# A change to a kernel

A Trainium2 kernel in Tile. Each change is traced through the code before it is run; then its result is given, and at the end why.

## The inputs

From the reference program:

~~~python
D_MODEL = 1024
BATCH = 1
SEQ = 512
DEPTH = 1
BRANCH_WIDTH = D_MODEL
N_BRANCH = 3
EPS = 1e-6
NEG_INF = -1e30
FORCED = 1e4
LRU_WIDTH = BRANCH_WIDTH
LRU_BLOCKS = 8
LRU_BLOCK = LRU_WIDTH // LRU_BLOCKS
CONV_WIDTH = 4
LRU_C = 8.0
NSA_HEADS = 16
NSA_KV_HEADS = 4
NSA_GROUP = NSA_HEADS // NSA_KV_HEADS
NSA_HEAD_DIM = BRANCH_WIDTH // NSA_HEADS
NSA_WIDTH = NSA_HEADS * NSA_HEAD_DIM
CMP_BLOCK = 32
CMP_STRIDE = 16
CMP_HIDDEN = 256
SLC_BLOCK = 64
SLC_TOP_N = 8
SLC_Q_BLOCK = 64
WINDOW = 256
Q_BLOCK = 128
GLA_HEADS = 4
GLA_KEY_WIDTH = D_MODEL // 2
GLA_VALUE_WIDTH = BRANCH_WIDTH
GLA_DK = GLA_KEY_WIDTH // GLA_HEADS
GLA_DV = GLA_VALUE_WIDTH // GLA_HEADS
GLA_GATE_RANK = 16
GLA_TAU = 16.0
GLA_CHUNK = 32
REL_BUCKETS = 32
REL_MAX_EXACT = 16
REL_MAX_DIST = 128
D_FF = -(-8 * D_MODEL // (3 * 256)) * 256
IN_WIDTH = sum(IN_SIZES)
DEPTH_2 = 2
N_MIXERS = 2
SSD_D_INNER = 2 * D_MODEL
SSD_HEAD_DIM = 64
SSD_N_HEADS = SSD_D_INNER // SSD_HEAD_DIM
SSD_N_GROUPS = 4
def setup_inputs(seed=0):
    out = dict(first_inputs(seed))
    for name, value in second_inputs(seed + 1).items():
        if name != "x":
            out[name + "_2"] = value
    return out
def setup_inputs(seed=0):
    import zlib
    import numpy as np
    out = dict(_drawn_inputs(seed))
    spreads = {}
    factors = {'lru_b_gates': 8.0,
     'ssd_conv_b_2': 8.0,
     'ssd_d_2': 8.0,
     'ssd_norm_w_2': 8.0,
     'moe_b_router_group_2': 8.0,
     'moe_b_router_expert_2': 7.078}
    for name, (base, spread) in spreads.items():
        noise = np.random.default_rng([zlib.crc32(name.encode()), seed]).standard_normal(out[name].shape)
        drawn = base * np.exp(spread * noise) if base else spread * noise
        out[name] = jnp.asarray(drawn.astype(out[name].dtype))
    for name, factor in factors.items():
        out[name] = (out[name] * factor).astype(out[name].dtype)
    return out
~~~

## The kernel

This version passes the check below. Parts that the changes do not touch are left out, as marked.

~~~python
import math
from contextlib import ExitStack
import numpy as np
import concourse.bass as bass
import concourse.tile as tile
from concourse import mybir
F = mybir.dt.float32
R = mybir.dt.float32r
BF = mybir.dt.bfloat16
I32 = mybir.dt.int32
U32 = mybir.dt.uint32
AF = mybir.ActivationFunctionType
OP = mybir.AluOpType
# ... lines 14 to 44 left out
    def tile(self, shape, dtype, **kw):
        n = int(np.prod(shape[1:]))
        v = self.t[:shape[0], self.at:self.at + n]
        self.at += n
        return v if len(shape) == 2 else v.rearrange("p (a b) -> p a b", b=shape[-1])
# ... lines 50 to 112 left out
class Base:
# ... lines 114 to 160 left out
    def split(self, raw, hi, lo):
        nc = self.nc
        nc.scalar.activation(hi, raw, AF.Copy)
        nc.vector.tensor_tensor(lo, raw, hi, op=OP.subtract)
# ... lines 165 to 171 left out
    def piece(self, segs, r0, kn):
# ... lines 173 to 175 left out
        for j, half in enumerate(self.wslot().half):
# ... lines 177 to 187 left out
            (self.second if j else nc.vector).tensor_tensor(lo[:, :, :o], t[:, :, :o], h, op=OP.subtract)
# ... lines 189 to 257 left out
    def split2(self, halves):
# ... lines 259 to 261 left out
        for j, (t, lo) in enumerate(halves):
            h = hi[:, 4 * j:4 * j + 4, :t.shape[2]]
            if self.late > 0:
                nc.scalar.activation(h, t, AF.Identity, bias=self.zero)
            else:
                nc.scalar.activation(h, t, AF.Copy)
            (nc.gpsimd if j or self.late > 0 else nc.vector).tensor_tensor(lo, t, h, op=OP.subtract)
# ... lines 269 to 310 left out
    def rsqrt(self, pool, ss, scale, eps, name, r=None):
        n = ss.shape[1]
        v = pool.tile([128, n], F, name=name + "v")
        self.nc.vector.tensor_scalar(v, ss, scale, eps, op0=OP.mult, op1=OP.add)
# ... lines 315 to 317 left out
    def softplus(self, pool, out, y, n, name):
# ... lines 319 to 322 left out
        nc.scalar.activation(z, ab, AF.Exp, scale=-1.0)
# ... lines 324 to 345 left out
    def transpose_split(self, src, hi, lo, t, res=False):
        nc = self.nc
        c = slice(128 * t, 128 * t + 128)
        for h in range(2):
# ... lines 350 to 358 left out
            nc.vector.tensor_tensor(L, v, H, op=OP.subtract)
class Block1:
# ... lines 361 to 405 left out
    def lru(self, hT, yd, side):
# ... lines 407 to 412 left out
        def conv(n, j, T, ps):
# ... lines 414 to 419 left out
            nc.scalar.activation(xc, ps, AF.Identity, bias=self.v_cb[:, n:n + 1], scale=cw(3))
            for w in (2, 1, 0):
                nc.vector.scalar_tensor_tensor(xc, xp[:, w:w + 512], cw(w), xc, op0=OP.mult, op1=OP.add)
            def gates():
                th = []
                for g in range(2):
# ... lines 426 to 428 left out
                    nc.scalar.activation(h, pg, AF.Tanh, bias=self.hbg[:, g * 8 + n:g * 8 + n + 1], scale=0.5)
                    th.append(h)
                t = t4[:, j]
                nc.scalar.activation(t, th[0], AF.Tanh, bias=self.m2sp[:, n:n + 1], scale=self.m2sp[:, n:n + 1])
                e = q.tile([128, 512], F, name="e")
                nc.scalar.activation(e, th[0], AF.Exp, bias=self.m4sp[:, n:n + 1], scale=self.m4sp[:, n:n + 1])
                r0 = q.tile([128, 512], F, name="r0", tag="r0")
                nc.vector.tensor_scalar(r0, e, 0.5, 0.5, op0=OP.mult, op1=OP.add)
                nc.vector.scalar_tensor_tensor(e, t, 1.0, r0, op0=OP.subtract, op1=OP.mult)
# ... lines 438 to 443 left out
        def gate(j, T, ps):
            v = T[3][:, j]
            nc.scalar.activation(v, ps, AF.Copy)
            def gelu():
# ... lines 448 to 450 left out
                nc.scalar.activation(s, s, AF.Tanh, scale=0.044715 * math.sqrt(2.0 / math.pi))
                nc.vector.scalar_tensor_tensor(v, s, 1.0, v, op0=OP.add, op1=OP.mult)
            later.append(gelu)
        def tail(n, T):
            t4, a4, u4, g4 = T
            nc.scalar.activation(t4, t4, AF.Sqrt, scale=-0.25)
# ... lines 457 to 491 left out
    def nsa_tables(self, st, q):
# ... lines 493 to 499 left out
        self.cb = p.tile([128, 16, 56], F, name="cb")
# ... lines 501 to 507 left out
        nc.vector.tensor_tensor(tb, tb, t31, op=OP.subtract)
# ... lines 509 to 512 left out
        nc.gpsimd.memset(self.cb[:, :, 0:15], 0.0)
        nc.gpsimd.memset(self.cb[:, :, 31:56], BIG)
        nc.vector.tensor_tensor(self.cb[:, :, 15:31], ps[:, :256].rearrange("p (c h) -> p h c", h=16),
                                self.cc("cmask")[:, None, :].to_broadcast([128, 16, 16]), op=OP.add)
    def nsa_skew(self):
# ... lines 518 to 522 left out
        nc.vector.tensor_copy(tb.rearrange("p (u h) -> p u h", h=16), self.ntb[:, None, :].to_broadcast([32, 8, 16]))
# ... lines 524 to 528 left out
        for u in range(8):
            nc.sync.dma_start(self.skew[:, 16 * u:16 * u + 16], rv[16 * u:16 * u + 16][:, None, :].to_broadcast([16, 16, 384]))
# ... lines 531 to 561 left out
    def cmp_hidden(self, ty):
# ... lines 563 to 567 left out
        for m in range(2):
# ... lines 569 to 576 left out
            s = q.tile([128, 124], F, name="cs")
# ... lines 578 to 580 left out
            nc.scalar.activation(s, s, AF.Tanh, scale=math.sqrt(2.0 / math.pi))
# ... lines 582 to 587 left out
    def cmp_out(self, ty):
# ... lines 589 to 591 left out
        if ty == 0:
# ... lines 593 to 599 left out
            for e in range(2):
                r = slice(64 * e, 64 * e + 64)
                nc.scalar.activation(self.kcH[r], z, AF.Copy)
                nc.vector.tensor_tensor(self.kcL[r, e::2], z[:, e::2], self.kcH[0:64, e::2], op=OP.subtract)
        else:
# ... lines 605 to 614 left out
            nc.vector.tensor_tensor(zl, z, zh, op=OP.subtract)
# ... lines 616 to 619 left out
    def nsa_q(self, g, x):
# ... lines 621 to 623 left out
        def ev(j, ps):
            for h in range(2):
                s = ps[64 * h:64 * h + 64]
                hi = Q[H, 2 * j + h]
                nc.scalar.activation(hi, s, AF.Copy, scale=0.125)
                nc.vector.scalar_tensor_tensor(Q[L, 2 * j + h], s, 0.125, hi, op0=OP.mult, op1=OP.subtract)
        yield from self.g_fm2([(self.a["w_in"][0], 2048 + 256 * g, 256)], x, ev)
    def nsa_kv(self, hf, x):
# ... lines 632 to 638 left out
        def ev_k(j, ps):
            for g in range(2):
# ... lines 641 to 644 left out
                nc.vector.tensor_tensor(KL[r, j], s, KH[r, j], op=OP.subtract)
                nc.scalar.activation(KH[64 - 64 * g:128 - 64 * g, j], s, AF.Copy)
        def ev_v(t, ps):
            v = ps[:, 0:256].rearrange("p (y g d) -> p y g d", y=2, g=2)
            for g in range(2):
                V = self.nV[2 * hf + g]
                nc.scalar.activation(V[:, t, :, 0:64], v[:, :, g], AF.Copy)
                nc.vector.tensor_tensor(V[:, t, :, 64:128], v[:, :, g], V[:, t, :, 0:64], op=OP.subtract)
        yield from self.g_fm2([(w_in, 3584 + o, 128), (w_in, 4096 + o, 128)], x, ev_k)
        yield from self.g_tm2([(w_in, 3840 + o, 128), (w_in, 4352 + o, 128)], x, ev_v)
    def nsa_gates(self, x):
        nc, w_in = self.nc, self.a["w_in"][0]
        def ev(j, ps):
            gt = self.cq.tile([48, 512], F, name="gt")
            nc.scalar.activation(gt, ps[0:48], AF.Tanh, scale=0.5)
# ... lines 660 to 671 left out
    def nsa_cmp(self, g):
        nc, sp = self.nc, self.nsp
        Q = self.nQ[g]
        pc = self.mm("pc", "lg")
        pcv = pc.rearrange("p (b h c) -> p b h c", b=4, h=4)
# ... lines 677 to 683 left out
        for b in range(4):
            nc.vector.tensor_tensor(C[:, b], pcv[:, b], self.cb[:, 4 * g:4 * g + 4, 24 - 8 * b:56 - 8 * b], op=OP.add)
# ... lines 686 to 688 left out
        nc.vector.tensor_tensor(Cf, Cf, m[:, :, None].to_broadcast([128, 16, 32]), op=OP.subtract)
        nc.scalar.activation(Cf, Cf, AF.Exp)
# ... lines 691 to 695 left out
        nc.vector.tensor_tensor(lv, lv, self.cc("cvalid")[:, :, None].to_broadcast([128, 4, 4]), op=OP.mult)
        nc.gpsimd.tensor_tensor(Cf, Cf, l[:, :, None].to_broadcast([128, 16, 32]), op=OP.mult)
        return C
    def nsa_a(self, g, b, ty, out):
# ... lines 700 to 712 left out
        for h in range(4):
# ... lines 714 to 723 left out
            nc.vector.tensor_tensor_reduce(out=s, in0=ps[:, at:at + n], in1=self.ring[h][:, o:o + n], scale=1.0,
                                           scalar=-3.0e38, op0=OP.add, op1=OP.max, accum_out=M[:, h:h + 1])
            S.append(s)
            if h % 2:
                m = slice(h - 1, h + 1)
                nc.vector.tensor_scalar(M[:, m], M[:, m], -1.0, None, op0=OP.mult)
                for i in (h - 1, h):
                    nc.scalar.activation(S[i], S[i], AF.Exp, bias=M[:, i:i + 1], accum_out=L[:, i:i + 1])
# ... lines 732 to 785 left out
    def nsa(self, x, yd, fills):
# ... lines 787 to 790 left out
        bias = self.in_slot("nsa_bias", 5, [128, 4, 256], F, 10240)
# ... lines 792 to 795 left out
        for n, (g, b, ty) in enumerate(steps):
# ... lines 797 to 802 left out
            if n < 31:
                if n % 8 == 1 and g < 3:
                    self.nsa_bias(g + 1, lambda h: bias[:, h])
                if n % 8 == 7:
                    fill.flush()
                    for h in range(4):
                        (nc.scalar.copy if h % 2 else nc.gpsimd.tensor_copy)(self.ring[h][:, 256:512], bias[:, h])
# ... lines 810 to 837 left out
    def gla_project(self, h, x, p):
# ... lines 839 to 843 left out
        def ev_qk(j, ps):
            nc.scalar.activation(qk[:, j], ps, AF.Copy, scale=(128.0 ** -0.5, 1.0)[j])
        def ev_v(t, ps):
            nc.scalar.activation(v[:, t], ps[:, :256], AF.Copy)
        def ev_og(t, ps):
            o = og[:, t]
            nc.scalar.activation(o, ps[:, :256], AF.Tanh, scale=0.5)
# ... lines 851 to 854 left out
    def gla_head(self, h, yd):
# ... lines 856 to 862 left out
        nc.scalar.activation(la, pg, AF.Abs, bias=self.v_ba[:, h:h + 1])
        nc.scalar.activation(la, la, AF.Exp, scale=-1.0)
        nc.scalar.activation(la, la, AF.Ln, bias=1.0)
        m = q.tile([128, 512], F, name="lm")
        nc.vector.tensor_scalar(m, pg, self.v_ba[:, h:h + 1], 0.0, op0=OP.add, op1=OP.min)
        nc.vector.tensor_tensor(la, m, la, op=OP.subtract)
# ... lines 869 to 883 left out
        nc.vector.tensor_tensor(kE.rearrange("p (n i) -> p n i", i=32), ge[:, :, None].to_broadcast([128, 16, 32]),
                                Gc, op=OP.subtract)
        nc.scalar.activation(kE, kE, AF.Exp, scale=1.0 / 16.0)
        nc.vector.tensor_tensor(kE, kE, qk[:, 1], op=OP.mult)
        yield
        nc.gpsimd.tensor_tensor(kD.rearrange("p (n i) -> p n i", i=128),
                                ge[:, 3:16:4][:, :, None].to_broadcast([128, 4, 128]),
                                G.rearrange("p (n i) -> p n i", i=128), op=OP.subtract)
        at = self.mm("at", "lg")
        for c in range(4):
            E = self.E[c % 2]
            for m_ in range(4):
                i = 4 * c + m_
                nc.scalar.activation(E[:, m_, 32 * m_:], G[:, 128 * c + 32 * m_:128 * c + 128], AF.Exp,
                                     scale=1.0 / 16.0, bias=gn[:, i:i + 1])
            qv = q.tile([128, 4, 128], F, name="qv")
            nc.vector.tensor_tensor(qv, E, qk[:, 0, 128 * c:128 * c + 128][:, None, :].to_broadcast([128, 4, 128]),
# ... lines 901 to 906 left out
            if c == 0:
                nc.scalar.activation(kD, kD, AF.Exp, scale=1.0 / 16.0)
                nc.gpsimd.tensor_tensor(kD, kD, qk[:, 1], op=OP.mult)
                nc.scalar.activation(qG, G, AF.Exp, scale=1.0 / 16.0)
                nc.gpsimd.tensor_tensor(qG, qG, qk[:, 0], op=OP.mult)
                eg = q.tile([128, 4], F, name="eg")
                nc.scalar.activation(eg, ge[:, 3:16:4], AF.Exp, scale=1.0 / 16.0)
        aT = q.tile([128, 4, 128], F, name="aT")
        nc.vector.tensor_tensor(aT, at.rearrange("p (c q) -> p c q", c=4),
                                self.cc("le")[:, None, :].to_broadcast([128, 4, 128]), op=OP.mult)
# ... lines 917 to 967 left out
    def merge_gates(self, hT, b, p, th, lin, cols, keep=None):
        nc = self.nc
        for c in range(1024 // cols):
            def ev(j, ps):
                t = p.tile([128, 512], F, name="mth", bufs=2 if keep else 8)
                nc.scalar.activation(t, ps, AF.Tanh, scale=0.5)
# ... lines 974 to 979 left out
    def merge_branch(self, b, yd, acc, p, th, mh):
# ... lines 981 to 987 left out
        for c in range(2):
            def ev(j, ps):
# ... lines 990 to 996 left out
                if b == 2:
                    hi, lo = mh[0][:, 4 * c + j], mh[1][:, 4 * c + j]
                    nc.scalar.activation(hi, o, AF.Copy, scale=0.5)
                    nc.vector.scalar_tensor_tensor(lo, o, 0.5, hi, op0=OP.mult, op1=OP.subtract)
# ... lines 1001 to 1035 left out
    def ffn(self, hT, x1):
# ... lines 1037 to 1039 left out
        with ExitStack() as s2:
# ... lines 1041 to 1044 left out
            for part, (c0, c1) in enumerate(((0, 6), (6, 11))):
                H = {}
                for c in range(c0, c1):
                    sg = [None] * 2
                    def ev(j, ps):
                        if j < 2:
                            sg[j] = p.tile([128, 512], F, name="sg", bufs=4)
                            nc.scalar.activation(sg[j], ps, AF.Tanh, scale=0.5)
                            nc.vector.scalar_tensor_tensor(sg[j], sg[j], 1.0, ps, op0=OP.add, op1=OP.mult)
                        else:
# ... lines 1055 to 1058 left out
                            nc.scalar.activation(hi, t, AF.Copy, scale=0.5)
                            nc.vector.scalar_tensor_tensor(lo, t, 0.5, hi, op0=OP.mult, op1=OP.subtract)
# ... lines 1061 to 1131 left out
                        self.ntp = self.pool(s3, "nsat", bufs=2)
                        self.nsp = self.pool(s3, "nsas", side="right")
                        proj = self.gla_project(0, x, gh)
                        self.nsa(x, yd[1], [
                            ([self.nsa_q(2, x)], 4),
                            ([self.nsa_kv(1, x)], 8),
                            ([self.nsa_q(3, x), part(proj, 4)], 8),
                            ([proj], 8)])
                    self.order = range(5)
                    sr.close()
                    gh = [gh, self.pool(s2, "glah1", bufs=1)]
                    self.gp2 = self.pool(s2, "gla2", bufs=1)
                    self.gp3 = self.pool(s2, "gla3", bufs=2)
                    self.gla_setup(self.gp2)
                    tp = self.pool(sr, "mth", side="right")
                    rest = self.gla(x, yd[2], lambda h: self.gla_project(h, x, gh[h % 2]),
                                    self.merge_gates(hT, 1, tp, th, self.g_fm2, 256))
                    rest.flush()
                sb.close()
                self.banks(s1, mm=4)
                with ExitStack() as s2:
                    mp = self.pool(s2, "mrg1")
                    mh = [mp.tile([128, 8, 512], R, name=f"mh{i}") for i in range(2)]
                    with ExitStack() as s3:
                        p = self.pool(s3, "mrg2", bufs=1)
                        acc = p.tile([128, 8, 512], F, name="macc")
                        for b in (1, 0, 2):
                            if b == 0:
                                th = [tp.tile([128, 512], F, name="mth", bufs=8) for _ in range(8)]
                                for j, t in enumerate(th):
                                    nc.sync.dma_start(t, td[j])
                            elif b == 2:
                                th = []
                                for _ in self.merge_gates(hT, b, tp, th, self.g_fm, 512):
                                    pass
                            self.merge_branch(b, yd[b], acc, p, th, mh)
                    sr.close()
                    self.xres = self.pool(st, "xres", side="right")
                    x1 = self.xres.tile([128, 4, D], F, name="x1")
                    self.x = x1
                    self.moe_setup()
                    self.block1_out(mh, x1, hT)
                self.ffn(hT, x1)
class Block2:
    ALPHA = 4.0 ** 0.25
    def ln_stats(self, p, x, t, sums, j, out=(None, None)):
        nc = self.nc
        nm = p.tile([128, 1], F, name="lnm", bufs=4) if out[0] is None else out[0]
        nc.vector.tensor_tensor(nm, sums[:, 0:1], sums[:, 1:2], op=OP.add)
        nc.vector.tensor_scalar(nm, nm, -1.0 / D, None, op0=OP.mult)
        ss = p.tile([128, 1], F, name="lnss", bufs=4)
        nc.scalar.activation(j, x[:, t], AF.Square, bias=nm, accum_out=ss)
        return nm, self.rsqrt(p, ss, 1.0 / D, 1e-5, "ln", out[1])
    def ln_apply(self, x, t, stats, g, b, y):
        nc = self.nc
        nm, r = stats
        nc.vector.scalar_tensor_tensor(y, x[:, t], nm, g, op0=OP.add, op1=OP.mult)
        nc.vector.scalar_tensor_tensor(x[:, t], y, r, b, op0=OP.mult, op1=OP.add)
    def bc_row(self, t, ap):
        self.nc.sync.dma_start(t, bass.AP(tensor=ap.tensor, offset=ap.offset, ap=[[0, 128], [1, t.shape[1]]]))
    def ssd(self, x):
        nc, a, tc = self.nc, self.a, self.tc
        w = a["ssd_w_in_2"][0]
        with ExitStack() as st:
            self.banks(st, mm=4)
            xT = self.stage_in("xTs")
            q = self.pool(st, "ssd2", bufs=2)
            p = self.pool(st, "ssd3")
            s1 = st.enter_context(ExitStack())
            q1 = self.pool(s1, "ssd1", bufs=2)
            for t in range(4):
                self.transpose_split(x[:, t], xT[0], xT[1], t)
            hw = self.load_cols(p, [a["ssd_conv_w_2"][0].rearrange("w (k p) -> (w k) p", p=128),
                                    a["ssd_conv_b_2"].rearrange("a (k p) -> (a k) p", p=128)],
                                q1.tile([128, 128], F, name="cbm"), "vec2")
            nc.vector.tensor_scalar(hw, hw, 0.5, None, op0=OP.mult)
            dtb = self.row(p, a["ssd_dt_bias_2"][0], 32, "dtb")
            ar = self.row(p, a["ssd_a_log_2"][0], 32, "alog")
            dr = self.row(p, a["ssd_d_2"][0], 32, "dskip")
            nc.scalar.activation(ar, ar, AF.Exp)
# ... lines 1212 to 1218 stand in the diff
            def ev_dt(j, ps):
                z = Scratch(q.tile([128, 2048], F, name="dtz", tag="xsT"))
                r = z.tile([32, 512], F)
                nc.scalar.activation(r, ps[:32], AF.Copy)
                pt = self.tp()
                for c in range(4):
                    nc.tensor.transpose(pt[:, 32 * c:32 * c + 32], r[:, 128 * c:128 * c + 128], self.ident[:32, :32])
                y = z.tile([128, 4, 32], F)
                nc.vector.tensor_tensor(y, pt[:, :128].rearrange("p (c e) -> p c e", c=4),
                                        dtb[:, None, :].to_broadcast([128, 4, 32]), op=OP.add)
                fl = lambda v: v.rearrange("p c e -> p (c e)")
                self.softplus(z, fl(dt_), fl(y), 128, "dts")
                da = z.tile([128, 4, 32], F)
                nc.vector.scalar_tensor_tensor(da, dt_, -1.0, ar[:, None, :].to_broadcast([128, 4, 32]),
                                               op0=OP.mult, op1=OP.mult)
# ... lines 1234 to 1243 stand in the diff
                    nc.tensor.matmul(pr[:32, 128 * c:128 * c + 128], lhsT=da[:, c], rhs=self.cc("le"),
                                     start=True, stop=True)
                nc.vector.tensor_copy(r, pr[:32])
                nc.sync.dma_start(csd, r)
            self.lin_fm([(w, 5120, 32)], xx, ev_dt)
            def conv(n, ps, out):
                xp = q1.tile([128, 515], F, name="xp")
                nc.gpsimd.memset(xp[:, :3], 0.0)
                nc.scalar.activation(xp[:, 3:], ps, AF.Copy)
                cw = lambda i: hw[:, i * 24 + n:i * 24 + n + 1]
                xc = q1.tile([128, 512], F, name="xc")
                nc.scalar.activation(xc, ps, AF.Identity, bias=hw[:, 96 + n:97 + n], scale=cw(3))
                for i in (2, 1, 0):
                    nc.vector.scalar_tensor_tensor(xc, xp[:, i:i + 512], cw(i), xc, op0=OP.mult, op1=OP.add)
                nc.scalar.activation(xp[:, :512], xc, AF.Tanh)
                nc.vector.scalar_tensor_tensor(out, xp[:, :512], 1.0, xc, op0=OP.add, op1=OP.mult)
            sums = p.tile([128, 4, 2], F, name="lnsum")
            B = [None] * 5
            bc = lambda v: v[:, :, None].to_broadcast([128, 8, 64])
            e8 = lambda v: v.rearrange("p (e d) -> p e d", e=8)
            def project(g):
                xsT = q.tile([128, 4, 512], F, name="xsT", tag="xsT")
                BT = q1.tile([128, 512], F, name="BT")
                CT = q1.tile([128, 512], F, name="CT")
                Bt = q1.tile([128, 4, 128], F, name="Bt")
                B[g] = xsT, BT, CT, Bt
                def ev_bc(j, ps):
                    conv(16 + 4 * j + g, ps, (BT, CT)[j])
                def ev_x(j, ps):
                    conv(4 * g + j, ps, xsT[:, j])
                yield from self.g_fm([(w, 4096 + 128 * g, 128), (w, 4608 + 128 * g, 128)], xx, ev_bc)
                yield from self.g_fm([(w, 2048 + 512 * g, 512)], xx, ev_x)
                pt = self.tp()
                for c in range(4):
                    nc.tensor.transpose(pt[:, 128 * c:128 * c + 128], BT[:, 128 * c:128 * c + 128], self.ident)
                nc.scalar.activation(Bt, pt.rearrange("p (c n) -> p c n", c=4), AF.Copy)
            def prep(g, c):
                xsT, BT, CT, Bt = B[g]
                hs = slice(8 * g, 8 * g + 8)
                cl = slice(128 * c, 128 * c + 128)
                csB = q.tile([128, 8, 128], F, name="csB", tag="csB")
# ... lines 1285 to 1293 stand in the diff
                xs = q1.tile([128, 512], F, name="xs")
                nc.scalar.activation(xs, px, AF.Copy)
                pcb = self.tp()
# ... lines 1297 to 1303 stand in the diff
                nc.gpsimd.tensor_tensor(e8(t), e8(xs), bc(dr[:, hs]), op=OP.mult)
                if c < 3:
                    nc.gpsimd.tensor_tensor(e8(xs), e8(xr), bc(dte[:, c, hs]), op=OP.mult)
                return csB, xs, xr, t
            def main(g, c, pre, state, y):
                xsT, BT, CT, Bt = B[g]
                csB, xs, xr, t = pre
                hs = slice(8 * g, 8 * g + 8)
                cl = slice(128 * c, 128 * c + 128)
                sn = None
                if c < 3:
                    pS = self.tp("pS")
                    nc.tensor.matmul(pS, lhsT=Bt[:, c], rhs=xs, start=True, stop=True)
                    sn = q1.tile([128, 512], F, name="state")
                    if c:
                        nc.gpsimd.tensor_tensor(e8(sn), e8(state), bc(cd[:, c, hs]), op=OP.mult)
                        nc.vector.tensor_tensor(sn, sn, pS, op=OP.add)
                    else:
                        nc.vector.tensor_copy(sn, pS)
                if c:
                    yo = self.acc("yo")
                    nc.tensor.matmul(yo, lhsT=CT[:, cl], rhs=state, start=True, stop=True)
                    nc.vector.tensor_tensor(e8(y[:, c]), e8(yo), bc(ecs[:, c, hs]), op=OP.mult)
                    nc.gpsimd.tensor_tensor(t, t, y[:, c], op=OP.add)
                yd = self.acc("yd")
                for e in range(8):
                    nc.tensor.matmul(yd[:, 64 * e:64 * e + 64], lhsT=csB[:, e], rhs=xr[:, 64 * e:64 * e + 64],
                                     start=True, stop=True)
                nc.vector.tensor_tensor(y[:, c], yd, t, op=OP.add)
                return sn
            yh, yl = (self.in_slot(n, 5 + i, [128, 4, 512], R) for i, n in enumerate(("ssd_yh", "ssd_yl")))
            def zgate(g, y):
                nwr = q.tile([128, 512], F, name="nwr", bufs=1)
                self.bc_row(nwr, a["ssd_norm_w_2"][0, 512 * g:512 * g + 512])
                def ev_z(t, ps):
                    z = q.tile([128, 512], F, name="zt", tag="zt", bufs=1)
                    nc.scalar.activation(z, ps, AF.Tanh, scale=0.5)
                    nc.vector.scalar_tensor_tensor(z, z, 1.0, ps, op0=OP.add, op1=OP.mult)
                    nc.vector.scalar_tensor_tensor(y[:, t], y[:, t], 0.5, z, op0=OP.mult, op1=OP.mult)
                    ss = q.tile([128, 1], F, name="yss", bufs=4)
                    nc.scalar.activation(z, y[:, t], AF.Square, accum_out=ss)
                    r = self.rsqrt(q, ss, 1.0 / 512.0, 1e-5, "yr")
                    nc.vector.scalar_tensor_tensor(y[:, t], y[:, t], r, nwr, op0=OP.mult, op1=OP.mult)
                yield from self.g_tm([(w, 512 * g, 512)], xx, ev_z)
            def finish(g, y):
                for t in range(4):
                    c = slice(128 * t, 128 * t + 128)
                    pt = self.tp()
                    for j in range(4):
                        nc.tensor.transpose(pt[:, 128 * j:128 * j + 128], y[:, t, 128 * j:128 * j + 128], self.ident)
                    v = pt.rearrange("p (j t) -> p j t", j=4)
                    nc.scalar.activation(yh[:, :, c], v, AF.Copy)
                    nc.vector.tensor_tensor(yl[:, :, c], v, yh[:, :, c], op=OP.subtract)
            def out_proj(g):
                def ev_o(t, h, ps):
                    xv = x[:, t, 512 * h:512 * h + 512]
                    if g < 3:
                        nc.vector.scalar_tensor_tensor(xv, xv, 1.0 if g else self.ALPHA, ps, op0=OP.mult, op1=OP.add)
                        return
                    nc.vector.scalar_tensor_tensor(xv, xv, 1.0, ps, op0=OP.mult, op1=OP.add, accum_out=sums[:, t, h:h + 1])
                yield from self.g_out(a["ssd_w_out_2"][0], lambda k: (yh[:, k], yl[:, k]), ev_o, wrow=512 * g)
            fill = Fill()
            for _ in project(0):
                pass
            y = None
            for g in range(4):
                pre = prep(g, 0)
                if g < 3:
                    fill.add(project(g + 1))
                if g:
                    if g < 3:
                        fill.step(4)
                    finish(g - 1, y)
                    if g < 3:
                        fill.step(4)
                    fill.add(out_proj(g - 1))
                y = q.tile([128, 4, 512], F, name="ssy", bufs=1)
                fill.add(zgate(g, y))
                total = (12 if g < 3 else 0) + (8 if g else 0) - (8 if 0 < g < 3 else 0) + 4
                state = None
# ... lines 1384 to 1398 left out
class Attn:
    def rope_tables(self, p, q):
# ... lines 1401 to 1410 left out
        nc.vector.tensor_scalar(k, k, magic, None, op0=OP.subtract)
# ... lines 1412 to 1421 left out
        nc.scalar.activation(cos, ang, AF.Sin, scale=0.5)
# ... lines 1423 to 1447 left out
    def att(self, x):
        nc, a = self.nc, self.a
        w = a["attn_w_qkv_2"][0]
        with ExitStack() as st:
# ... lines 1452 to 1458 left out
            pc = self.pool(s1, "att4")
            self.ca = pc.tile([128, c.shape[1]], F, name="catt")
            nc.sync.dma_start(self.ca, c)
            cos, sin = self.rope_tables(pc, p2)
# ... lines 1463 to 1496 left out
            bc = lambda v: v[:, :, None].to_broadcast([128, 8, 64])
# ... lines 1498 to 1535 left out
    def att_qk(self, g, w, xx, cos, sin):
        nc, p2 = self.nc, self.ap2
        mask = [(i + 8) % 16 if i < 16 else i for i in range(32)]
        for which, name in enumerate(("qT", "kT")):
            dst = self.aT[g][name] = self.ap1.tile([128, 4, 512], F, name=name, tag=name)
            for half in range(2):
                def ev(j, ps):
                    d = dst[:, 2 * half + j]
                    s = p2.tile([128, 512], F, name="rs", tag="rs")
                    nc.scalar.activation(s, ps, AF.Copy, scale=(0.125, 1.0)[which])
# ... lines 1546 to 1569 left out
    def att_a(self, g, i, par, ML, S=None):
# ... lines 1571 to 1580 left out
        for h0 in range(0, 4, per):
# ... lines 1582 to 1587 left out
            for hh in range(per):
                h = 2 * (h0 + hh) + par
                c = slice(N * hh, N * hh + N)
                nc.vector.tensor_tensor_reduce(out=s[:, c], in0=ps[:, c], in1=mk, scale=1.0, scalar=-3.0e38,
# ... lines 1592 to 1595 left out
        for h in out:
            nc.scalar.activation(out[h], out[h], AF.Exp, bias=nm[:, h // 2:h // 2 + 1], accum_out=ML[:, i, 1, h:h + 1])
# ... lines 1598 to 1620 left out
    def att_weights(self, p, ML):
# ... lines 1622 to 1634 left out
        for g in range(3):
            nc.vector.tensor_tensor(f[:, g], ml[g][:, :, 0], mx, op=OP.subtract)
        nc.scalar.activation(f, f, AF.Exp)
# ... lines 1638 to 1650 left out
class Moe:
    CAP = 64
    def moe_setup(self):
        nc, a, p = self.nc, self.a, self.xres
        self.routers = []
        with ExitStack() as st:
# ... lines 1657 to 1659 left out
            for i in range(2):
# ... lines 1661 to 1668 left out
                col = lambda n: gb[:, 16 * i + 8 * n:16 * i + 8 * n + 8][:, :, None].to_broadcast([128, 8, 40])
# ... lines 1670 to 1690 left out
        nc.gpsimd.tensor_tensor(self.lt16[:, 0], self.cc("le"), self.ident, op=OP.subtract)
# ... lines 1692 to 1730 left out
    def route_tile(self, x, i, t, pl, p, y):
# ... lines 1732 to 1742 left out
        tt(w[:, 0:32], self.cc("egrp"), ix[:, 0, 0:1].to_broadcast([128, 32]), op=OP.not_equal)
# ... lines 1744 to 1746 left out
        tt(self.ohs[:, t], self.cc("sio")[:, None, 0:32].to_broadcast([128, 2, 32]),
           ix[:, 1, 0:2][:, :, None].to_broadcast([128, 2, 32]), op=OP.is_equal)
# ... lines 1749 to 1752 left out
        nc.scalar.activation(z, x[:, t].rearrange("p (f k) -> p k f", k=8), AF.Identity, bias=m, scale=r)
        nc.scalar.activation(X[:, 0], z, AF.Copy)
        tt(X[:, 1], z, X[:, 0], op=OP.subtract)
# ... lines 1756 to 1763 left out
    def one_hot(self, t, e):
        self.nc.vector.tensor_tensor(self.OH[:, t].rearrange("p (e s) -> p e s", e=4),
                                     self.cc("sio1")[:, None, :].to_broadcast([128, 4, 64]),
                                     self.pos[:, t, e:e + 4][:, :, None].to_broadcast([128, 4, 64]), op=OP.is_equal)
    def moe_gates(self, p):
# ... lines 1769 to 1772 left out
        nc.vector.tensor_tensor(w, self.rL[:, :, 0:4], g8[:, :, 0:1].to_broadcast([128, 4, 4]), op=OP.subtract)
        nc.scalar.activation(w, w, AF.Exp)
        nc.vector.tensor_reduce(gs, w, axis=AX.X, op=OP.add)
        nc.vector.tensor_tensor(ex, e8[:, :, 1], e8[:, :, 0], op=OP.subtract)
        nc.scalar.activation(ex, ex, AF.Exp)
# ... lines 1778 to 1781 left out
    def moe_values(self, p, keep):
        nc = self.nc
        pt = nc.gpsimd.tensor_tensor
        b32 = lambda v: v[:, :, None].to_broadcast([128, 4, 32])
# ... lines 1786 to 1792 left out
        pt(self.val[:, :, :, 2], ga, self.val[:, :, :, 1], op=OP.subtract)
        self.val2 = keep.tile([128, 4, 2, 4], R, name="val2")
        for k in range(2):
# ... lines 1796 to 1798 left out
            pt(self.val2[:, :, k, 2], self.gate[k], self.val2[:, :, k, 1], op=OP.subtract)
    def moe_spill(self, keep, p):
        nc = self.nc
        tt, ts, stt = nc.vector.tensor_tensor, nc.vector.tensor_scalar, nc.vector.scalar_tensor_tensor
        pc = self.tp("pc")
        for t in range(4):
            nc.tensor.matmul(pc[:, 0:32], lhsT=self.lt16[:, 1], rhs=self.O[:, t], start=(t == 0), stop=(t == 3))
        nc.vector.tensor_copy(self.cnt, pc[:, 0:32])
# ... lines 1807 to 1817 left out
        tt(st, end, nb, op=OP.subtract)
# ... lines 1819 to 1822 left out
        tt(key, self.pos, st[:, None, :].to_broadcast([128, 4, 32]), op=OP.add)
        ts(ge, self.pos, 64.0, None, op0=OP.is_gt)
        stt(key, key, far, ge, op0=OP.add, op1=OP.mult)
        ts(key, key, far, None, op0=OP.subtract)
# ... lines 1827 to 1831 left out
        tt(cmp, end[:, None, :].to_broadcast([128, 16, 32]), self.cc("sio")[:, 0:16][:, :, None].to_broadcast([128, 16, 32]),
# ... lines 1833 to 1883 left out
    def experts_mid(self, ps, n=2):
# ... lines 1885 to 1888 left out
        nc.scalar.activation(th, g, AF.Tanh, scale=0.5)
# ... lines 1890 to 1899 left out
    def experts_down(self, piece, H, gate, n=2, between=lambda: None):
        nc = self.nc
        r = slice(0, 64 * n)
        py = [self.mm("py0"), self.mm("py1")]
# ... lines 1904 to 1914 left out
        for c in range(2):
            s = slice(512 * c, 512 * c + 512)
            nc.scalar.activation(yy[r, 0, s], py[c][r], AF.Copy, scale=gate)
            nc.vector.scalar_tensor_tensor(yy[r, 1, s], py[c][r], gate, yy[r, 0, s], op0=OP.mult, op1=OP.subtract)
# ... lines 1919 to 1945 left out
    def moe_overflow(self, i, x, X2, wg, wu, wd):
        nc, tc, q = self.nc, self.tc, self.mq
        n = nc.values_load(self.etab[0:1, 16:17], min_val=0, max_val=15)
        with tc.For_i(0, n) as j:
# ... lines 1950 to 1953 left out
            for k in range(2):
                nc.vector.tensor_tensor(eq[k], self.cc("sio")[:, None, :].to_broadcast([128, 4, 64]),
                                        self.rk[k][:, :, None].to_broadcast([128, 4, 64]), op=OP.is_equal)
                nc.vector.tensor_scalar(self.rk[k], self.rk[k], 64.0, None, op0=OP.subtract)
            nc.vector.tensor_tensor(OH, eq[0], eq[1], op=OP.add)
            XG = q.tile([128, 8, 256], F, name="XG", bufs=2)
            for k in range(8):
# ... lines 1961 to 1965 left out
                nc.scalar.activation(XG[:, k, 0:64], ps[:, 0:64], AF.Identity, bias=self.gcol[:, i, 1, k:k + 1],
                                     scale=self.gcol[:, i, 0, k:k + 1])
# ... lines 1968 to 1999 left out
    def gathered(self, i, xg, k, ps):
        self.nc.scalar.activation(xg[:, k], ps, AF.Identity, bias=self.gcol[:, i, 1, k:k + 1], scale=self.gcol[:, i, 0, k:k + 1])
# ... lines 2002 to 2033 left out
    def norm_start(self):
        self.lnst2 = self.mq.tile([128, 4, 2], F, name="lnst2")
        self.nc.vector.scalar_tensor_tensor(self.lnst2, self.tok[:, None, 0:2].to_broadcast([128, 4, 2]), 0.0, self.lnst,
# ... lines 2037 to 2160 left out
~~~

## The check

Each version is built for the chip and then run in the instruction-level simulator with its race detector on. The run must end, and the outputs must be finite and agree with the reference within bounds. A version can fail by a data race, a semaphore race, a deadlock, NaN or inf, wrong values, a read of memory that it has not written, or a refusal by the build. The simulator fills memory that was never written with NaN and refuses most reads of bytes that still belong to an earlier tile. Tile gives a tile its slot at its first write; tiles of one tag take their slots in the order in which the code first writes them, while other ready work may be reordered; a deadlock over slots is found when the kernel is built. The race detector takes semaphore waits and drains, with what follows from them, as order. Queue order serves between TensorE's matmuls and transposes, except in the row-tile case below; on another engine it does not order a compute instruction's write after an earlier compute instruction's read, whatever the distance. It also counts as data races, when nothing orders them, two engines on one PSUM bank and 32-partition quadrant, reads included; two matmuls from different row tiles of one tiling mode into one bank and quadrant; and two Pool instructions in which different Q7 cores both read or both write the same 16 partitions, the cores being counted from each operand's start partition. A wait on an engine's compute instruction covers its earlier compute instructions. Most reads of SBUF or PSUM bytes last written under another tensor's name are refused, padding included.

## Change 1, to the kernel above

~~~diff
--- before.py
+++ after.py
@@ -1212,7 +1212,7 @@
             xx = lambda k: (xT[0][:, k], xT[1][:, k])
             dt_ = p.tile([128, 4, 32], F, name="dt")
             dte = p.tile([128, 4, 32], F, name="dte")
-            cs = p.tile([128, 4, 32], F, name="cs")
+            ncs = p.tile([128, 4, 32], F, name="ncs")
             ecs = p.tile([128, 4, 32], F, name="ecs")
             cd = p.tile([128, 4, 32], F, name="cd")
             csd = tc.dram_tile([32, 512], F, name="csd")
@@ -1234,10 +1234,10 @@
                 pc = self.tp()
                 nc.tensor.matmul(pc[:, 0:128], lhsT=self.cc("le"), rhs=fl(da), start=True, stop=True)
                 nc.tensor.matmul(pc[:, 128:256], lhsT=self.ones512, rhs=fl(da), start=True, stop=True)
-                nc.vector.tensor_copy(fl(cs), pc[:, 0:128])
+                nc.vector.tensor_scalar(fl(ncs), pc[:, 0:128], -1.0, None, op0=OP.mult)
                 nc.scalar.activation(fl(ecs), pc[:, 0:128], AF.Exp)
                 nc.scalar.activation(fl(cd), pc[:, 128:256], AF.Exp)
-                nc.vector.tensor_tensor(fl(dte), pc[:, 128:256], fl(cs), op=OP.subtract)
+                nc.vector.tensor_tensor(fl(dte), pc[:, 128:256], fl(ncs), op=OP.add)
                 nc.scalar.activation(fl(dte), fl(dte), AF.Exp)
                 pr = self.tp()
                 for c in range(4):
@@ -1285,9 +1285,7 @@
                 src = csd[8 * g:8 * g + 8, cl]
                 nc.sync.dma_start(csB, bass.AP(tensor=src.tensor, offset=src.offset, ap=[[0, 128], [512, 8], [1, 128]]))
                 for e in range(8):
-                    nc.vector.tensor_scalar(csB[:, e], csB[:, e], cs[:, c, 8 * g + e:8 * g + e + 1], 0.0,
-                                            op0=OP.subtract, op1=OP.min)
-                nc.scalar.activation(csB, csB, AF.Exp)
+                    nc.scalar.activation(csB[:, e], csB[:, e], AF.Exp, bias=ncs[:, c, 8 * g + e:8 * g + e + 1])
                 px = self.tp()
                 for j in range(4):
                     nc.tensor.transpose(px[:, 128 * j:128 * j + 128], xsT[:, j, cl], self.ident)
@@ -1297,7 +1295,7 @@
                 nc.tensor.matmul(pcb[:, :128], lhsT=BT[:, cl], rhs=CT[:, cl], start=True, stop=True)
                 cb = q1.tile([128, 128], F, name="cbm")
                 nc.vector.tensor_tensor(cb, pcb[:, :128], self.cc("le"), op=OP.mult)
-                nc.gpsimd.tensor_tensor(csB, csB, cb[:, None, :].to_broadcast([128, 8, 128]), op=OP.mult)
+                nc.vector.scalar_tensor_tensor(csB, csB, 1.0, cb[:, None, :].to_broadcast([128, 8, 128]), op0=OP.min, op1=OP.mult)
                 xr = q1.tile([128, 512], F, name="xr")
                 nc.vector.tensor_tensor(e8(xr), e8(xs), bc(dt_[:, c, hs]), op=OP.mult)
                 t = q1.tile([128, 512], F, name="xd")
~~~

### Trace

1. The diff, hunk by hunk.
 - Pool `p`: the tile `cs` [128,4,32] F becomes `ncs`, same shape, 512 bytes per partition.
 - `ev_dt`: VectorE writes `ncs` = -1.0 × `pc[:, 0:128]` instead of a copy; `dte` is now `pc[:, 128:256]` plus `ncs`.
 - `prep`: eight VectorE `tensor_scalar` (subtract, min 0.0) and one whole-tile Exp become eight ScalarE Exp over `csB[:, e]` [128,128], with bias `ncs[:, c, 8g+e]`.
 - `prep`: the GpSimd product of `csB` and `cb` becomes a VectorE `scalar_tensor_tensor`: min with 1.0, then times `cb`.

2. Who writes `ncs` before it is read? `nc.vector.tensor_scalar(fl(ncs), pc[:, 0:128], -1.0, None, op0=OP.mult)` writes all 128 columns in `ev_dt`, under the new name. `self.lin_fm(...)` runs before `project(0)` and the first `prep(0, 0)`. Indices: g=0,c=0,e=0 reads column 0 of chunk 0; g=2,c=1,e=3 reads column 19 of chunk 1; g=3,c=3,e=7 reads column 31 of chunk 3. All lie inside. No printed line still names the old `cs` tile; lines 1384-1398 are left out. Nothing in the printed code reads an unwritten tile.

3. Is `dte` unchanged? Before it was total - cs; now it is total + (-cs). Negation is exact in fp32, so the value is the same. The subtraction has one PSUM input and one SBUF input, which suits VectorE.

4. Are the new operands legal? The bias is [128,1] F at partition 0, and the Trainium skill's ScalarE page gives `func(scale * in + bias)` with such a pointer operand. The `scalar_tensor_tensor` has `csB` and broadcast `cb`, both SBUF from partition 0 and of shape [128,8,128], so its two inputs share a quadrant. In-place output repeats the input's pattern. No PSUM operand is new on GpSimd. This closes.

5. Are orders lost? `csB` is loaded by DMA, then ScalarE writes eight disjoint slices, VectorE rewrites the tile, and `main` reads it as `lhsT=csB[:, e]`. All are tracked tile accesses, with semaphores generated. `csB` keeps tag "csB", and `cb` keeps its pool and tag with a VectorE reader in place of GpSimd. Following GpSimd work on `t` reads `xs` and `dr`, not `csB`. No slot order changes, since first writes stay in code order.

6. What does Exp now receive? `csB[s, e, l]` is the row cs[l], loaded from `csd`; the bias is -cs[s]. The argument is cs[l] - cs[s]. `da` is -dt × exp(a_log), so cs falls through the chunk. For l ≥ s the argument is ≤ 0 up to rounding, and the value is at most about 1. For l < s it is positive. Before, `min` with 0.0 came before Exp, so it saw nothing above 0. Now the clamp comes after.

7. How large can it get? At s=127, l=0 it is the sum of dt·exp(a_log) over 127 positions. fp32 exp overflows above about 88.7, which needs a mean dt·exp(a_log) of about 0.70. The values of `ssd_a_log_2` and `ssd_dt_bias_2` are not printed, and `factors` leaves both at their drawn scale. A head with A=16 needs mean dt of only 0.044; with A=1, softplus around zero is already 0.69. With 32 heads and 4 chunks, a head past the bound is likely, though not shown. A middle pair s=64, l=0 needs twice the mean.

8. Does an inf survive? `scalar_tensor_tensor(csB, csB, 1.0, ..., op0=OP.min, op1=OP.mult)` gives min(inf, 1.0) = 1.0. `cb` is `pcb` times `le`, which must be zero at l < s, so the product is 0. On the diagonal and above, min with 1.0 equals exp of the clamped argument. The output is therefore finite and equal to the earlier one within rounding.

9. The inf nevertheless stands in `csB` between ScalarE's write and VectorE's read. The check demands finite outputs, and NaN or inf on the way is among the failures. The passing code clamps before this Exp, so its finiteness says nothing about the new argument.

10. Forecast: ordering, space, indices and final values close. The riskiest access is the unclamped Exp into `csB`; its overflow depends on unprinted inputs, and if it occurs the inf is met on the way at the Exp, on every schedule. The later min would repair the outputs, which leaves a real chance of a pass.

Verdict before the run: it produces NaN or inf (chance of passing: 35 in 100).

### Result

The version produced NaN or inf.

~~~text
NonfiniteError: dt.float32@csB_11036_set+640:[[1024, 128], [1, 128]]_acted has 2348 nonfinite elements, 14.3310546875%
~~~

## Trying a fix

Steps 6, 7 and 9 found this fault. `csB_11036`, offset 640 = 5 × 128, is the slice e = 5; its 2348 nonfinite elements of 128 × 128 are 14.33 per cent. The argument must be capped before Exp, in one whole-tile instruction that leaves the bias on ScalarE.

~~~diff
--- before.py
+++ after.py
@@ -1285,4 +1285,6 @@
                 src = csd[8 * g:8 * g + 8, cl]
                 nc.sync.dma_start(csB, bass.AP(tensor=src.tensor, offset=src.offset, ap=[[0, 128], [512, 8], [1, 128]]))
+                nc.vector.scalar_tensor_tensor(csB, ncs[:, c, hs][:, :, None].to_broadcast([128, 8, 128]), -1.0, csB,
+                                               op0=OP.mult, op1=OP.min)
                 for e in range(8):
                     nc.scalar.activation(csB[:, e], csB[:, e], AF.Exp, bias=ncs[:, c, 8 * g + e:8 * g + e + 1])
~~~

The new line stores min(cs[l], cs[s]), so adding the bias -cs[s] gives at most 0 and Exp at most 1, on every input. Pairs below the diagonal are still zeroed by `cb`. No tile or PSUM use is added; both inputs are full-partition SBUF operands of shape [128, 8, 128]. The small remaining risk is a refusal of the broadcast first input or of output in place over the second, both forms printed elsewhere. Chance of passing: 93 in 100.

The patched version passed the check.

The pass confirms that the cap before Exp cures the fault: every argument is at most 0, and the bias stays on ScalarE. It does not show that a later min repairs an inf, since none now arrives; the patched version was not run on a chip. The patch gives up a part of the change, for VectorE again works on `csB` ahead of Exp, and it leaves the min with 1.0 with almost nothing to do.

## Why change 1 failed

The rule that decides the case is the check's own: an inf in an activation's result, which the message marks `_acted`, fails the version, whatever a later instruction makes of it. Before the change, `tensor_scalar` with `op1=OP.min` and 0.0 bounded every argument ahead of the exponential, the masked triangle included.

On a chip the harm is unclear. The code's min would bring +inf to 1.0, and the Trainium skill's ScalarE page gives exp of +Inf as +Inf; what a finite overflowing argument returns, and how VectorE's min treats inf, was not run.

The trace in hindsight. The forecast was right. Steps 6, 7 and 9 decided it, and they hold. Step 7 rested on values not printed (`ssd_a_log_2`, `ssd_dt_bias_2`) and called overflow "likely, though not shown"; the result settles that. Its 127 summands for s=127, l=0 recount correctly. Step 8's repair of an inf by the min was reached by neither run: the first stopped at the inf, and in the patched version none arises. The patched version's pass does support steps 3 to 5 on `dte`, the operands and the order, as far as this check tests them. Step 2 left lines 1384-1398 open; the pass turned up no trouble there.

To carry over. When a clamp is moved from before an exponential to after it, bound the raw argument over the whole tile, masked triangle included: this check refuses an inf in an intermediate even if a later min and mask would remove it.
